# A change to a kernel

A Trainium2 kernel in Tile. Each change is traced through the code before it is run; then its result is given, and at the end why.

## The inputs

From the reference program:

~~~python
D_MODEL = 2048
BATCH = 1
SEQ = 256
DEPTH = 2
HEAD_DIM = 128
FOX_HEADS = D_MODEL // (2 * HEAD_DIM)
NSA_HEADS = D_MODEL // (2 * HEAD_DIM)
NSA_GROUP_SIZE = 4
NSA_KV_GROUPS = NSA_HEADS // NSA_GROUP_SIZE
FOX_W = FOX_HEADS * HEAD_DIM
NSA_W = NSA_HEADS * HEAD_DIM
NSA_KV_W = NSA_KV_GROUPS * HEAD_DIM
ROPE_DIM = HEAD_DIM // 4
ROPE_THETA = 500000.0
CMP_LEN = 32
CMP_STRIDE = 16
CMP_HIDDEN = 256
SLC_LEN = 64
SLC_TOP = 16
WINDOW = 512
FOX_Q_BLOCK = 128
NSA_Q_BLOCK = 64
FFN_HIDDEN = ((8 * D_MODEL + 3 * 256 - 1) // (3 * 256)) * 256
EPS = 1e-6
NEG_INF = -1e30
FORCE_SCORE = 1e6
IN_SIZES = [FOX_W, FOX_W, FOX_W, FOX_HEADS, NSA_W,
            NSA_KV_W, NSA_KV_W, NSA_KV_W, NSA_KV_W, NSA_KV_W, NSA_KV_W,
            NSA_HEADS * 3, D_MODEL, D_MODEL]
IN_W = sum(IN_SIZES)
kernel_name = "fox_nsa_parallel_hybrid"
_drawn_inputs = setup_inputs
def setup_inputs(seed: int = 0) -> dict:
    key = jax.random.key(seed)
    ks = jax.random.split(key, 24)
    f32 = jnp.float32
    def w(k, shape, fan_in):
        return jax.random.normal(k, shape, f32) * (fan_in ** -0.5)
    def gain(k):
        return 1.0 + 0.02 * jax.random.normal(k, (DEPTH, D_MODEL), f32)
    L = DEPTH
    return {
        "x": jax.random.normal(ks[0], (BATCH, SEQ, D_MODEL), f32),
        "norm_mix_pre": gain(ks[1]),
        "norm_mix_post": gain(ks[2]),
        "norm_ffn_pre": gain(ks[3]),
        "norm_ffn_post": gain(ks[4]),
        "w_in": w(ks[5], (L, D_MODEL, IN_W), D_MODEL),
        "fox_forget_bias": jax.random.uniform(ks[6], (L, FOX_HEADS), f32, 1.0, 4.0),
        "cmp_k_pe": 0.1 * jax.random.normal(ks[7], (L, CMP_LEN, HEAD_DIM), f32),
        "cmp_k_w1": w(ks[8], (L, CMP_LEN * HEAD_DIM, CMP_HIDDEN), CMP_LEN * HEAD_DIM),
        "cmp_k_w2": w(ks[9], (L, CMP_HIDDEN, HEAD_DIM), CMP_HIDDEN),
        "cmp_v_pe": 0.1 * jax.random.normal(ks[10], (L, CMP_LEN, HEAD_DIM), f32),
        "cmp_v_w1": w(ks[11], (L, CMP_LEN * HEAD_DIM, CMP_HIDDEN), CMP_LEN * HEAD_DIM),
        "cmp_v_w2": w(ks[12], (L, CMP_HIDDEN, HEAD_DIM), CMP_HIDDEN),
        "w_up_fox": w(ks[13], (L, FOX_W, D_MODEL), FOX_W),
        "w_up_nsa": w(ks[14], (L, NSA_W, D_MODEL), NSA_W),
        "w_out": w(ks[15], (L, D_MODEL, D_MODEL), D_MODEL),
        "w_ffn_gate": w(ks[16], (L, D_MODEL, FFN_HIDDEN), D_MODEL),
        "w_ffn_up": w(ks[17], (L, D_MODEL, FFN_HIDDEN), D_MODEL),
        "w_ffn_down": w(ks[18], (L, FFN_HIDDEN, D_MODEL), FFN_HIDDEN),
    }
def setup_inputs(seed=0):
    import zlib
    import numpy as np
    out = dict(_drawn_inputs(seed))
    spreads = {}
    factors = {'norm_ffn_post': 3.556, 'cmp_k_pe': 4.977}
    for name, (base, spread) in spreads.items():
        noise = np.random.default_rng([zlib.crc32(name.encode()), seed]).standard_normal(out[name].shape)
        drawn = base * np.exp(spread * noise) if base else spread * noise
        out[name] = __import__('jax').numpy.asarray(drawn.astype(out[name].dtype))
    for name, factor in factors.items():
        out[name] = (out[name] * factor).astype(out[name].dtype)
    return out
~~~

## The kernel

This version passes the check below. Parts that the changes do not touch are left out, as marked.

~~~python
import math
from collections import deque
from contextlib import ExitStack
import numpy as np
import concourse.bass as bass
import concourse.tile as tile
from concourse import mybir
from concourse._compat import with_exitstack
F32 = mybir.dt.float32
F32R = mybir.dt.float32r
BF16 = mybir.dt.bfloat16
I32 = mybir.dt.int32
AF = mybir.ActivationFunctionType
OP = mybir.AluOpType
AX = mybir.AxisListType
DEPTH, SEQ, DM = 2, 256, 2048
HD = 128
FH, NH, NG, HG = 8, 8, 2, 4
FOXW = FH * HD
FFN = 5632
IN_W = 9760
ROPE = 32
CL, CS, CHID = 32, 16, 256
NC = (SEQ - CL) // CS + 1
THETA = 500000.0
EPS = 1e-6
NEG = -1e30
SCALE = HD ** -0.5
C_FQ, C_FK, C_FV, C_FF = 0, 1024, 2048, 3072
C_NQ, C_NKC, C_NVC, C_NKS, C_NVS, C_NKW, C_NVW = 3080, 4104, 4360, 4616, 4872, 5128, 5384
C_NG, C_GF, C_GN = 5640, 5664, 7712
KT = DM // 128
FFN_PARTS = ((0, 5), (5, 11))
SEVEN = 2
SLOTS = 37
RAWS = 5
IDLE = (10, 1)
LAG = (3, 4)
SKEW = 6
KEPT = (1, 1)
ROOM_OUT = 10
REST = 2
ROOM_MIX = 16
ROOM_DOWN = 9
def host_consts():
    parts, at = [], {}
    pos = 0
    def put(name, a):
        nonlocal pos
        full = np.zeros((128, a.shape[1]), np.float32)
        full[: a.shape[0]] = a
        at[name] = (pos, a.shape[0], a.shape[1])
        parts.append(full)
        pos += a.shape[1]
    f = np.float32
    i = np.arange(128)
# ... lines 57 to 60 left out
    def table(p):
        ang = p.astype(f)[:, None] * inv[None, :]
        c, s = np.cos(ang).astype(f), np.sin(ang).astype(f)
        return np.concatenate([c, c], 1), np.concatenate([-s, s], 1)
# ... lines 65 to 85 left out
CONSTS, AT = host_consts()
@with_exitstack
def trunk(ctx: ExitStack, tc: tile.TileContext, I: dict, consts: bass.AP, out: bass.AP):
    nc = tc.nc
    cp = ctx.enter_context(tc.tile_pool(name="cp", bufs=1))
    sp = ctx.enter_context(tc.tile_pool(name="sp", bufs=2))
    rp = ctx.enter_context(tc.tile_pool(name="rp", bufs=RAWS))
    S = ctx.enter_context(tc.tile_pool(name="S", bufs=SLOTS))
    banks = [ctx.enter_context(tc.tile_pool(name=f"b{i}", bufs=1, space=bass.MemoryType.PSUM)) for i in range(8)]
    dp = ctx.enter_context(tc.tile_pool(name="dp", bufs=1, space=bass.MemoryType.DRAM))
    ctx.enter_context(tc.manual_schedule())
    act, dve, pool, pe = nc.scalar, nc.vector, nc.gpsimd, nc.tensor
    def slot(shape, dt, name):
        return S.tile(shape, dt, tag="s", name=name)
    stage = {}
    def open_stage(name):
        stage["guard"] = tc.tile_pool(name=name, bufs=2, side="right")
        stage["pool"] = stage["guard"].__enter__()
    def close_stage():
        stage.pop("guard").__exit__(None, None, None)
        del stage["pool"]
    def small(shape, dt, name, bufs=2):
        return sp.tile(shape, dt, tag=name, name=name, bufs=bufs)
    def staged(shape, dt, name, bufs=2):
        return stage["pool"].tile(shape, dt, tag=name, name=name, bufs=bufs)
    use = {"main": deque(range(4)), "side": deque(range(4, 8))}
    def bank(i, name):
        return banks[i].tile([128, 512], F32, tag="b", name=name)
    def next_bank(kind, name):
        i = use[kind].popleft()
        use[kind].append(i)
        return bank(i, name)
    def main_ps(name):
        return next_bank("main", name)
    def side_ps(name):
        return next_bank("side", name)
    def f32(ap):
        return ap.bitcast(F32)
    def copy(eng, o, i, scale=None):
        if eng is act:
            act.activation(o, i, AF.Copy, scale=1.0 if scale is None else scale)
        elif scale is None:
            dve.tensor_copy(o, i)
        else:
            dve.tensor_scalar(o, i, scale, None, op0=OP.mult)
    def split(hi, lo, src, scale=None):
        copy(act, hi, src, scale)
        if scale is None:
            dve.tensor_tensor(lo, src, f32(hi), op=OP.subtract)
        else:
            dve.scalar_tensor_tensor(lo, src, scale, f32(hi), op0=OP.mult, op1=OP.subtract)
    x_in = I["x"][0]
    def load_x(src, xs):
        for t in range(2):
            for i in range(2):
                nc.sync.dma_start(xs[t][i], src[t * 128:(t + 1) * 128, i * 1024:(i + 1) * 1024])
        return xs
    def x_tiles(t):
        return [slot([128, 1024], F32, f"x{t}{i}") for i in range(2)]
    gp = slot([128, 2, 128], F32, "gp")
    gst, pst = gp[:64, 0], gp[:, 1]
    ct = cp.tile([128, consts.shape[1]], F32, name="ct")
    junk = cp.tile([128, 512], BF16, name="junk")
    warm = cp.tile([128, 2], F32, name="warm")
    dve.memset(junk, 0.0)
    dve.memset(warm[:, 0:1], -0.5)
    def load_gains(k):
        v = I[("norm_mix_pre", "norm_ffn_pre")[k]]
        nc.scalar.dma_start(gst[k * 32:(k + 1) * 32, :], v.rearrange("l (k p) -> (l k) p", p=128))
    nc.sync.dma_start(ct[:, 0:128], consts[:, 0:128])
    load_gains(0)
    copy(act, warm[:, 1:2], warm[:, 0:1])
    def cst(name):
        o, r, n = AT[name]
        return ct[:r, o:o + n]
    ident, tri = cst("ident"), cst("tri")
    ones = tri[:, 127:128].to_broadcast([128, 128])
    fb = cp.tile([128, DEPTH, 8], F32, name="fb")
    identb = cp.tile([128, 128], BF16, name="identb")
    masks = cp.tile([128, 288], BF16, name="masks")
    rows = cst("rows")
    def late_gen():
        nc.scalar.dma_start(ct[:, 128:], consts[:, 128:])
        load_gains(1)
        for k, nm in enumerate(("cmp_k_pe", "cmp_v_pe")):
            nc.scalar.dma_start(pst[k * 64:(k + 1) * 64, :], I[nm].rearrange("l p d -> (l p) d"))
# ... lines 172 to 174 left out
        for _ in range(6):
# ... lines 176 to 184 left out
    gT = cp.tile([128, 64], F32, name="gT")
    peT = cp.tile([128, 128], F32, name="peT")
    units = []
    def stream(w, k0, nk, c0, n, per=2):
        ids = []
        for k in range(k0, k0 + nk, per):
            ids.append(len(units))
            units.append({"src": (w, k, c0), "per": per, "n": n})
        return ids
    st = {"raw": 0, "split": 0, "steps": None, "next": 2, "alive": 0, "seen": 0, "calls": 0}
    def emit_raw(i):
        u = units[i]
        (w, k, c0), per, n = u["src"], u["per"], u["n"]
        t = rp.tile([128, 1024], F32, tag="raw", name="raw")
        u["raw"] = t[:, :per * n].rearrange("p (k n) -> p k n", k=per)
        nc.sync.dma_start(u["raw"], w[k * 128:(k + per) * 128, c0:c0 + n].rearrange("(k p) n -> p k n", p=128))
    def split_sums(g, u):
        def parts(src):
            hi, lo = slot([128, 2, 512], F32R, "wh"), slot([128, 2, 512], F32R, "wl")
            copy(act, hi, src)
            return hi, lo
        def low(hi, lo, src):
            dve.tensor_tensor(lo, src, f32(hi), op=OP.subtract)
        rg, ru = g.pop("raw"), u.pop("raw")
        gh, gl = parts(rg)
        q = (slot if g.get("own") else staged)([128, 2, 512], F32R, "wq")
        copy(act, q[:, 0], ru[:, 1])
        low(gh, gl, rg)
# ... lines 213 to 221 left out
        low(yh, yl, rg)
        g["right"] = [(h[:, i], l[:, i]) for h, l, i in
                      ((gh, gl, 0), (gh, gl, 1), (q[:, 0:1], q[:, 1:2], 0), (yh, yl, 1),
                       (xh, xl, 0), (yh, yl, 0), (xh, xl, 1))]
    def split_unit(i):
        u = units[i]
        while st["raw"] < min(i + RAWS, len(units)):
            emit_raw(st["raw"])
            st["raw"] += 1
        if "block" in u:
            yield from split_sums(u, units[u["block"]])
            return
        hi = slot([128, u["per"], u["n"]], F32R, "wh")
        lo = slot([128, u["per"], u["n"]], F32R, "wl")
        split(hi, lo, u.pop("raw"))
        u["hi"], u["lo"] = hi, lo
    room = {"ahead": 4, "slots": 16, "slow": False}
    def budget(units_alive, ahead=4):
        room["slots"], room["ahead"] = 2 * units_alive, ahead
    def advance():
        if st["steps"] is None:
            st["steps"] = split_unit(st["split"])
        st["alive"] += st["next"]
        try:
            st["next"] = next(st["steps"])
        except StopIteration:
            st["split"] += 2 if "block" in units[st["split"]] else 1
            st["steps"], st["next"] = None, 3 if st["split"] < len(units) and units[st["split"]].get("own") else 2
    def ensure(i):
        st["seen"] = max(st["seen"], i + 1)
        until = min(st["seen"] + room["ahead"], len(units))
        st["calls"] += 1
        if room["slow"] and st["calls"] % 2:
            until = 0
        late = st["split"] <= i
        while st["split"] <= i:
            advance()
        for _ in range(2 - late if st["split"] < 24 else 1 - late):
            if st["split"] < until and st["alive"] + st["next"] <= room["slots"]:
                advance()
    def finish(i):
        u = units[i]
        st["alive"] -= 0 if u.get("second") else 7 if u.get("own") else 6 if "block" in u else 2
        units[i]["hi"] = units[i]["lo"] = units[i]["right"] = None
    side = deque()
    waiting = deque()
    width = {"n": 2}
    def step(g):
        try:
            next(g)
            return True
        except StopIteration:
            return False
    def pump(n=1):
        for _ in range(n):
            while len(side) < width["n"] and waiting:
                side.append(waiting.popleft())
            if not side:
                return
            g = side.popleft()
            if step(g):
                side.append(g)
    def drain():
        while side or waiting:
            pump()
    class Once:
        def __init__(self, g):
            self.g, self.have, self.over = g, set(), False
        def __iter__(self):
            return self
        def __next__(self):
            try:
                self.have.update((next(self.g) or "").split())
            except StopIteration:
                self.over = True
                raise
        def need(self, key):
            while str(key) not in self.have and not self.over:
                step(self)
    def part(ids, ps, lhs, u, j, t, n, before=None):
# ... lines 302 to 313 left out
    def first_part(ps, lhs, u):
        hi, lo = units[u]["hi"], units[u]["lo"]
        n = units[u]["n"]
        for k in range(2):
            for i in range(2):
                pe.matmul(ps[0][:, :n], lhs(0, k)[i], hi[:, k, :], start=k == 0 and i == 0, stop=False)
        for k in range(2):
            pe.matmul(ps[0][:, :n], lhs(0, k)[0], lo[:, k, :], start=False, stop=False)
    def chunk(ids, lhs, evac, before=None, skew=0, head=0, on_t0=None, beside=None,
              after=None):
        n = units[ids[0]]["n"]
        ps = [main_ps(f"acc{t}") for t in range(2)]
        groups, j = [], 0
        while j < len(ids):
            size = head if j == 0 and head else skew if skew and j == len(ids) - skew else 1
            groups.append(range(j, j + size))
            j += size
        for gi, g in enumerate(groups):
            for t in range(2):
                for j in g:
                    ensure(ids[j])
                    if ids[j] == 0 and t == 0:
                        first_part(ps, lhs, 0)
                    else:
                        part(ids, ps, lhs, ids[j], j, t, n, before)
                    if t:
                        finish(ids[j])
                        if beside is not None:
                            step(beside)
                        if after is not None:
                            after(j)
                    pump()
                if gi == len(groups) - 1:
                    evac(t, ps[t][:, :n])
                    if t == 0 and on_t0 is not None:
                        on_t0()
    def product(ps, left, right, first, last):
        (ah, al), (bh, bl) = left, right
        pe.matmul(ps, ah, bh, start=first, stop=False)
        pe.matmul(ps, ah, bl, start=False, stop=False)
        pe.matmul(ps, al, bh, start=False, stop=last)
    def square_chunk(pairs, lhs, sums, between, evac, before=None, together=True, load=None,
                     skew=0, on_t0=None, lead=0):
        use["side"] = deque([7, 6] if lead else [7])
        at = {1: 6, 5: 1, 6: 0, 7: 7, 2: 4, 4: 5, 3: 3, 8: 2} if lead else {1: 2, 5: 0, 6: 1, 7: 6, 2: 4, 4: 5, 3: 3}
        ps = {}
        begun, last = set(), len(pairs) - 1
        def acc(f):
            if f not in ps:
                ps[f] = bank(at[f], f"acc{f}")
            return ps[f]
# ... lines 365 to 388 left out
        def pair_steps(ps_):
            return [(p, i, t) for p in ps_ for i in range(2) for t in range(2)]
# ... lines 391 to 416 left out
        at[8] = 2
# ... lines 418 to 421 left out
    def transpose4(dst, srcs):
        for j, s in enumerate(srcs):
            pe.transpose(dst[:, j * 128:(j + 1) * 128], s, ident)
    def rstd_of(ss, name, scaled=False):
        a = small([128, 8], F32, "nw", 4)
        r = small([128, 2], F32, name, 4)
# ... lines 428 to 439 left out
    def rope(x, heads, cos, sin, rows=128):
        h = ROPE // 2
        ta = small([128, 8, ROPE], F32, "ropea", 1)
        tb = small([128, 8, ROPE], F32, "ropeb", 1)
        a, b = ta[:rows, :heads], tb[:rows, :heads]
        pool.tensor_tensor(a, x[:, :, 0:ROPE], cos[:, None, :].to_broadcast([rows, heads, ROPE]), op=OP.mult)
        pool.tensor_tensor(b[:, :, 0:h], x[:, :, h:ROPE],
                           sin[:, None, 0:h].to_broadcast([rows, heads, h]), op=OP.mult)
        pool.tensor_tensor(b[:, :, h:ROPE], x[:, :, 0:h],
                           sin[:, None, h:ROPE].to_broadcast([rows, heads, h]), op=OP.mult)
        pool.tensor_tensor(x[:, :, 0:ROPE], a, b, op=OP.add)
    def to_aT(aT, t, c, x, gcol, spread=False, quick=False):
# ... lines 452 to 460 left out
        src = [tps[j // size][:, j % size * 128:(j % size + 1) * 128] for j in range(4)]
# ... lines 462 to 465 left out
        aT[t][c] = a
    def start_gen(t, xs, aT, rs, gcol):
        ss = small([128, 4], F32, "ss", 4)
        def rows(c):
            return xs[t][c // 2][:, (c % 2) * 512:(c % 2) * 512 + 512]
# ... lines 471 to 480 left out
    def quarters(v):
        return [[i[:, k:k + 512] for i in v[t] for k in (0, 512)] for t in range(2)]
    def turn_gen(t, ys, ssy, xs, aT, rs, gcol, keep, prompt):
        ry = rstd_of(ssy, "ry")
        if not prompt:
            yield "ry"
        ss = small([128, 4], F32, "ss", 4)
        x = quarters(xs)[t]
        def add(c):
            dve.scalar_tensor_tensor(x[c], ys[t][c], ry[:, 0:1], x[c], op0=OP.mult, op1=OP.add)
        add(0)
        add(1)
        for _ in range(LAG[t]):
            yield "add"
        for c in range(4):
            if c < 2:
                add(c + 2)
            to_aT(aT, t, c, x[c], gcol)
            act.activation(junk, x[c], AF.Square, accum_out=ss[:, c:c + 1])
            yield str(c)
        for i in range(2):
            nc.sync.dma_start(keep[t * 128:(t + 1) * 128, i * 1024:(i + 1) * 1024], xs[t][i])
        for _ in range(KEPT[t]):
            yield "kept"
        rs[t] = rstd_of(ss, "rs", True)
        yield "rs"
    def end_gen(t, ys, ssy, xs):
        ry = rstd_of(ssy, "ry")
        x = quarters(xs)[t]
        def store(queue, c):
            queue.dma_start(out[0, t * 128:(t + 1) * 128, c * 512:(c + 1) * 512], x[c])
# ... lines 512 to 518 left out
        yield "end"
    def sum_evac(ys, ssy, gb, c, partial, place):
        v = slice((c % 2) * 512, (c % 2) * 512 + 512)
        def go(t, p):
            y = ys[t][c]
            if partial:
                dve.tensor_tensor(y, p, y, op=OP.add)
                p = y
            act.activation(junk, p, AF.Square, accum_out=ssy[t][:, c:c + 1])
            ys[t][c] = place(t) or y
            def times_gain():
                dve.tensor_tensor(ys[t][c], p, gb[c // 2][:, v], op=OP.mult)
            return times_gain
        return go
    def gather(ps, y, hu, partial):
        add = lambda o, a, b: dve.tensor_tensor(o, a, b, op=OP.add)
        if not partial:
            copy(act, y[0][0], ps[1])
            add(hu[:, 0], ps[6], y[0][0])
            add(y[1][0], ps[7], hu[:, 0])
            add(y[0][1], ps[5], hu[:, 0])
            add(y[1][1], ps[5], y[1][0])
            return
        copy(act, hu[:, 0], ps[1])
        add(y[0][0], ps[1], y[0][0])
        add(hu[:, 1], ps[6], hu[:, 0])
        add(hu[:, 0], ps[7], hu[:, 1])
        add(hu[:, 1], ps[5], hu[:, 1])
        add(y[1][0], y[1][0], hu[:, 0])
        add(hu[:, 0], ps[5], hu[:, 0])
        add(y[0][1], y[0][1], hu[:, 1])
        add(y[1][1], y[1][1], hu[:, 0])
    def gain_rows(v, gb):
        for i in range(2):
            nc.sync.dma_start(gb[i], bass.AP(tensor=v.tensor, offset=v.offset + i * 1024,
                                             ap=[[0, 128], [1, 1024]]))
        return gb
    def softmax(dst, src, nm, sm):
        act.activation(dst, src, AF.Exp, bias=nm, accum_out=sm)
    def pv(o, v, p, first, last):
        (vh, vl), (ph, pl) = v, p
        pe.matmul(o, vh, ph, start=first, stop=False)
        pe.matmul(o, vh, pl, start=False, stop=False)
        pe.matmul(o, vl, ph, start=False, stop=last)
    def qk(o, q, k, more):
        (qh, ql), (kh, kl) = q, k
        pe.matmul(o, qh, kh, start=True, stop=False)
        pe.matmul(o, qh, kl, start=False, stop=False)
        pe.matmul(o, ql, kh, start=False, stop=not more)
    def store_o(oT, h, o):
        if h % 2 == 0:
            oT[h // 2] = slot([128, 2, 2, 256], F32R, "oT")
        t = oT[h // 2]
        split(t[:, h % 2, 0, :], t[:, h % 2, 1, :], o[:, :256])
    def fox_head(L, h):
# ... lines 574 to 594 left out
        P = slot([128, 384], F32, "P")
# ... lines 596 to 604 left out
        PT = slot([128, 2, 384], F32R, "PT")
# ... lines 606 to 615 left out
    def nsa_scores(L, h, q):
# ... lines 617 to 631 left out
        P = slot([128, 800], F32, "nP")
# ... lines 633 to 635 left out
        for t, b, src, at, n in pieces:
# ... lines 637 to 642 left out
        for t, b, src, at, n in pieces:
            dve.tensor_scalar(P[:, at:at + n], P[:, at:at + n], nm[:, 3, t, b:b + 1], None, op0=OP.mult)
        return P
    def nsa_pair(L, h, rest):
        nq, nv, vc, oT = L["nq"], L["nv"], L["vc"], L["onsa"]
        g = h // HG
        for _ in range(rest):
# ... lines 650 to 656 left out
        P = []
# ... lines 658 to 663 left out
        PA = []
# ... lines 665 to 673 left out
        for j, (p, at) in enumerate([(p, at) for p in P for at in (768, 784)]):
            pe.transpose(tc_[:NC, j * 128:(j + 1) * 128], p[:, at:at + NC], ident)
        PB, PC = slot([128, 2, 512], F32R, "PB"), slot([128, 2, 512], F32R, "PC")
# ... lines 677 to 703 left out
        src = bass.AP(tensor=tp.tensor, offset=tp.offset,
                      ap=[list(tp.ap[0]), [1, CL], [256, NG], [CS, NC]])
# ... lines 706 to 748 left out
        for _ in range(4):
# ... lines 750 to 791 left out
    def gates_gen(L, l):
# ... lines 793 to 810 left out
        for _ in range(4):
# ... lines 812 to 816 left out
        C = staged([128, 2, 256], F32R, "C", 1)
# ... lines 818 to 825 left out
        yield
    def squares(left, right, k0, nk, own=False, skew=0, lead=0):
        ks = range(k0, k0 + nk, 2)
        pairs = [[None, None] for k in ks]
# ... lines 830 to 832 left out
        for p, i in order:
            w, col = (left, right)[i]
            pairs[p][i] = stream(w, ks[p], 2, col, 512)[0]
        for g, u in pairs[lead:lead + SEVEN]:
            units[g].update(block=u, own=own)
            units[u]["second"] = True
        return pairs
    def plan(l):
        w = I["w_in"][l]
        P = {}
# ... lines 843 to 859 left out
        w = I["w_out"][l]
        P["out"] = [squares((w, 0), (w, 512), 0, KT, True, 0, 2),
                    [stream(w, 0, KT, 512 * c, 512) for c in (2, 3)]]
        P["ffn"], P["down"] = [], []
        for c0, c1 in FFN_PARTS:
            for c in range(c0, c1):
                if c < 2:
                    a = stream(I["w_ffn_gate"][l], 0, KT, 512 * c, 512)
                    P["ffn"].append((a, stream(I["w_ffn_up"][l], 0, KT, 512 * c, 512)))
                    continue
                P["ffn"].append(squares((I["w_ffn_gate"][l], 512 * c), (I["w_ffn_up"][l], 512 * c), 0, KT))
            w, k0, nk = I["w_ffn_down"][l], 4 * c0, 4 * (c1 - c0)
            P["down"].append([squares((w, 1024 * i), (w, 1024 * i + 512), k0, nk, False, SKEW * i if c0 else 0) for i in range(2)])
# ... lines 873 to 875 left out
    def run_layer(l, P, aT, rs, turns, x_src, x_mid, x_next):
        def lhs_a(t, kt):
            a = aT[t][kt // 4]
            return a[:, kt % 4, 0, :], a[:, kt % 4, 1, :]
        def wait_a(t, kt):
            turns[t].need(kt // 4)
            if t and kt == 4:
                budget(8)
            if l == 0 and kt % 4 == 2 and kt < 12:
                turns[t].need(kt // 4 + 1)
        open_stage(f"mix{l}")
        L = {"bl": {}, "ch": {}, "onsa": {}, "ofox": {}, "ps": {}}
        L["kT"] = [staged([128, 2, 528], F32R, "kT") for g in range(NG)]
        nq = L["nq"] = [slot([128, 1024], F32, f"nq{t}") for t in range(2)]
        L["kcvc"] = slot([128, 2, 512], F32, "kcvc")
        L["kskw"] = slot([128, 2, 512], F32, "kskw")
        nv = L["nv"] = [slot([128, 2, 512], F32R, f"nv{t}") for t in range(2)]
        sg = L["sg"] = staged([128, 2, 32], F32, "sg")
        def nsa_evac(c):
            lo, hi = C_FF + 432 * c, C_FF + 432 * (c + 1)
            def go(t, p):
                turns[t].need("rs")
                eng = act if t == 0 else dve
                r = rs[t][:, 0:1]
                for nm, at, n in segs:
                    a, b = max(at, lo), min(at + n, hi)
                    if a >= b:
                        continue
                    src, o = p[:, a - lo:b - lo], slice(a - at, b - at)
                    if nm == "ff":
                        copy(eng, sg[:, t, 0:8][:, o], src, r)
                    elif nm == "ng":
                        copy(eng, sg[:, t, 8:32][:, o], src, r)
                    elif nm == "nq":
                        copy(eng, nq[t][:, o], src, rs[t][:, 1:2])
                    elif nm == "kc":
                        copy(eng, L["kcvc"][:, t, o], src, r)
                    elif nm in ("ks", "kw"):
                        k = 0 if nm == "ks" else 256
                        copy(eng, L["kskw"][:, t, k + o.start:k + o.stop], src, r)
                    else:
                        k = 0 if nm == "vs" else 256
                        o = slice(k + o.start, k + o.stop)
                        split(nv[t][:, 0, o], nv[t][:, 1, o], src, r)
            return go
        width["n"] = 2
        for i, (c, ids) in enumerate(P["nsa"]):
# ... lines 923 to 931 left out
            if i == 1:
                L["w2"] = staged([128, 2, 2, 128], F32, "w2", 1)
                for k, nm in enumerate(("cmp_k_w2", "cmp_v_w2")):
                    nc.scalar.dma_start(L["w2"][:, k], I[nm][l].rearrange("(k p) n -> p k n", p=128))
# ... lines 936 to 948 left out
        def fox_evac(c):
            o = slice((c % 2) * 512, (c % 2) * 512 + 512)
            def go(t, p):
                eng = act if t == 0 else dve
                if c < 2:
                    copy(eng, fq[t][:, o], p, rs[t][:, 1:2])
                elif c < 4:
                    copy(eng, fk[t][:, o], p, rs[t][:, 0:1])
                else:
                    v = fv[t][c - 4] = slot([128, 2, 512], F32R, "fv")
                    split(v[:, 0, :], v[:, 1, :], p, rs[t][:, 0:1])
            return go
# ... lines 961 to 972 left out
        def lhs_o(oT):
            def go(t, kt):
                o = oT[kt // 2][:, kt % 2]
                return o[:, 0, t * 128:(t + 1) * 128], o[:, 1, t * 128:(t + 1) * 128]
            return go
        def mix_gen(t, c, rest=0):
            for _ in range(rest):
                yield
            m = mix[t][c // 2][:, (c % 2) * 512:(c % 2) * 512 + 512]
            tp = side_ps("mT")
            transpose4(tp, [m[:, j * 128:(j + 1) * 128] for j in range(4)])
            a = slot([128, 4, 2, 128], F32R, "mixT")
            split(a[:, :, 0, :], a[:, :, 1, :], tp.rearrange("p (k t) -> p k t", k=4))
            mixT[t][c] = a
            yield "made"
        sums = {}
        def left_gen(c, rows, home):
            n = 2 * SEVEN
            full = slot([128, 2, n, 128], F32, "full")
            for t in range(2):
                a = rows[t][c]
                dve.tensor_tensor(full[:, t], f32(a[:, :n, 0, :]), f32(a[:, :n, 1, :]), op=OP.add)
                yield
            v = full.rearrange("p t (q k) n -> p t q k n", k=2)
            a11, a12, a21, a22 = v[:, 0, :, 0], v[:, 0, :, 1], v[:, 1, :, 0], v[:, 1, :, 1]
            sm = slot([128, 4, SEVEN, 128], F32, "sm")
            dve.tensor_tensor(sm[:, 0], a21, a22, op=OP.add)
            dve.tensor_tensor(sm[:, 1], sm[:, 0], a11, op=OP.subtract)
            yield
            dve.tensor_tensor(sm[:, 2], a11, a21, op=OP.subtract)
            dve.tensor_tensor(sm[:, 3], a12, sm[:, 1], op=OP.subtract)
            yield
            hi, lo = home([128, 4, SEVEN, 128], F32R, "smh"), home([128, 4, SEVEN, 128], F32R, "sml")
            split(hi, lo, sm)
            sums["hi"], sums["lo"] = hi, lo
            yield
        def left_sums(c, rows, home):
            for _ in left_gen(c, rows, home):
                pass
        def lhs_s(f, p):
            i = (5, 6, 7, 3).index(f)
            return sums["hi"][:, i, p, :], sums["lo"][:, i, p, :]
        for nm in ("n", "f"):
            if nm == "f":
                budget(8)
            for c in range(4):
                ga, ua = P[nm][c]
                sgc = [None, None]
                def gate_evac(t, p):
                    sgc[t] = staged([128, 512], F32, "sgc")
                    act.activation(sgc[t], p, AF.Sigmoid, scale=rs[t][:, 0:1])
                def up_evac(t, p):
                    m = mix[t][c // 2][:, (c % 2) * 512:(c % 2) * 512 + 512]
                    if nm == "n":
                        dve.tensor_tensor(m, p, sgc[t], op=OP.mult)
                    else:
                        dve.tensor_tensor(sgc[t], p, sgc[t], op=OP.mult)
                        dve.tensor_tensor(m, m, sgc[t], op=OP.add)
                chunk(ga, lhs_a, gate_evac)
                if nm == "f" and c == 3:
                    room["slots"], room["ahead"] = ROOM_MIX, 5
                if c == 0:
                    drain()
                    if nm == "n":
                        for h in range(FH):
                            waiting.append(fox_head(L, h))
                chunk(ua, lhs_o(L["onsa"] if nm == "n" else L["ofox"]), up_evac)
                if nm == "f":
                    made = [Once(mix_gen(t, c, REST * (c == 3))) for t in range(2)]
                    waiting.extend(made)
                    if c == 2:
                        lefts = Once(left_gen(1, mixT, slot))
                        waiting.append(lefts)
        close_stage()
        xs, gb = [None, None], [None, None]
        def load_gains(v, home):
            def go():
                gb[:] = [home([128, 1024], F32, "gb") for i in range(2)]
                gain_rows(v, gb)
            return go
        def load_rows(src, home):
            def go():
                xs[:] = [[home([128, 1024], F32, "x") for i in range(2)], x_tiles(1)]
                load_x(src, xs)
            return go
        def lhs_m(t, kt):
            a = mixT[t][kt // 4]
            return a[:, kt % 4, 0, :], a[:, kt % 4, 1, :]
        def wait_m(t, kt):
            if kt == 12:
                made[t].need("made")
        def y_rows():
            return [[slot([128, 1024], F32, f"yg{t}{i}") for i in range(2)] for t in range(2)]
        def tail(couples, lhs, yg, partial, wait, gen, loads, xs, gb, last=False, lead=0):
            ys = quarters(yg)
            ssy = [small([128, 4], F32, "ssy", 4) for t in range(2)]
            turns = [None, None]
            def turn(t):
                while left:
                    left.popleft()()
                turns[t] = Once(gen(t, ys, ssy[t], xs))
                waiting.append(turns[t])
                step(turns[t])
                room["slow"] = t == 0
            left, z = deque(), []
            def place(c):
                def of(t):
                    if last and t and c:
                        return bank((7, 6, 1)[c - 1], "yb")
                    if c == 3 and partial:
                        if not t:
                            z.append(slot([128, 2, 512], F32, "z"))
                        return z[0][:, t]
                return of
            for i in range(2):
                pieces = (2 * i, 2 * i + 1)
                if i:
                    room["ahead"] = 11
                if len(couples[i]) == 2:
                    if loads[i] is not None:
                        loads[i]()
                    for c in pieces:
                        ev = sum_evac(ys, ssy, gb, c, False, place(c))
                        chunk(couples[i][c % 2], lhs, lambda t, p: ev(t, p)(), skew=8 if c == 3 else 0,
                              before=None if c else wait, on_t0=(lambda: turn(0)) if c == 3 else None)
                        if not c:
                            drain()
                    continue
                def between(ps):
                    hu = (staged if partial else slot)([128, 2, 512], F32, "hu", *[1] * partial)
                    gather(ps, [ys[t][2 * i:2 * i + 2] for t in range(2)], hu, partial)
                ev2 = [sum_evac(ys, ssy, gb, c, True, place(c)) for c in pieces]
                def sums_of(t, right, p):
                    left.append(ev2[right](t, p))
                    if len(left) > 1:
                        left.popleft()()
                square_chunk(couples[i], lhs, lhs_s, between, sums_of, None if i else wait, False, loads[i],
                             *((SKEW, lambda: turn(0)) if i else (0, None, lead)))
                if not i:
                    left.popleft()()
                    drain()
            turn(1)
            turns[0].need("kept")
            return turns
        budget(ROOM_OUT, 8)
        aT2, rs2 = [[None] * 4, [None] * 4], [None, None]
        g2 = (2 + l) * 16
        lefts.need("end")
        def load_late():
            load_rows(x_src, slot)()
            room["slots"] = 19
        turns2 = tail(P["out"], lhs_m, y_rows(), False, wait_m,
                      lambda t, ys, ss, xs: turn_gen(t, ys, ss, xs, aT2, rs2, g2, x_mid, False),
                      (load_gains(I["norm_mix_post"][l], slot), load_late), xs, gb, lead=2)
        xs, gb = [None, None], [None, None]
        def lhs_a2(t, kt):
            a = aT2[t][kt // 4]
            return a[:, kt % 4, 0, :], a[:, kt % 4, 1, :]
        def wait_a2(t, kt):
            turns2[t].need(kt // 4)
        hT = [[None] * 11, [None] * 11]
        made = [None, None]
        open_stage(f"ffn{l}")
        late = []
        def h_gen(t, c, hb):
            tp = side_ps("hT")
            transpose4(tp, [hb[:, t, j * 128:(j + 1) * 128] for j in range(4)])
            a = slot([128, 4, 2, 128], F32R, "hT")
            split(a[:, :, 0, :], a[:, :, 1, :], tp.rearrange("p (k t) -> p k t", k=4))
            hT[t][c] = a
            yield "made"
        def made_of(c, hb):
            for t in range(2):
                made[t] = Once(h_gen(t, c, hb))
                late.append(made[t])
        def hand_on():
            waiting.extend(late)
            late.clear()
        rest = [None, None]
        p2 = [None, None]
        def powers(t):
            p2[t], rest[t] = staged([128, 1], F32, "p2"), staged([128, 1], F32, "rest")
            r = rs2[t][:, 0:1].bitcast(I32)
            dve.tensor_scalar(p2[t].bitcast(I32), r, 0x7F800000, None, op0=OP.bitwise_and)
            dve.tensor_scalar(rest[t].bitcast(I32), r, 0x007FFFFF, 0x3F800000, op0=OP.bitwise_and, op1=OP.bitwise_or)
        def spread():
            for _ in range(6):
                yield
            tp = side_ps("rb")
            for t in range(2):
                pe.transpose(tp[:, t * 128:(t + 1) * 128], p2[t].to_broadcast([128, 128]), ident)
            sums["rb"] = staged([128, 2, 128], F32, "rb", 1)
            dve.tensor_copy(sums["rb"], tp[:, 0:256].rearrange("p (t n) -> p t n", t=2))
            yield "rb"
        def alike(have, j):
            if j < 4 or j % 2:
                return
            have.need("rb")
            rb = sums["rb"]
            for c, t in [(c, t) for c in range(j // 2 - 1 if j > 4 else 0, j // 2) for t in range(2)]:
                a = aT2[t][c].rearrange("p k s n -> p (k s) n")
                dve.tensor_tensor(a, f32(a), rb[:, t:t + 1, :].to_broadcast([128, 8, 128]), op=OP.mult)
        def one(shape, dt, name):
            return staged(shape, dt, name, 1)
        (a0, a1), (b0, b1) = FFN_PARTS
        def ffn(c):
            hb = staged([128, 2, 512], F32, "hb")
            c0, c1 = FFN_PARTS[c >= b0]
            if c >= 2:
                room["slots"] = SLOTS - 9 - (4 if c0 else 0) - 2 * (c - c0)
            if c < 2:
                ga, ua = P["ffn"][c]
                scale = rest if c else rs2
                def gate_evac(t, p):
                    if c == 0:
                        turns2[t].need("rs")
                        powers(t)
                    act.activation(hb[:, t], p, AF.Silu, scale=scale[t][:, 0:1])
                def up_evac(t, p):
                    dve.scalar_tensor_tensor(hb[:, t], p, scale[t][:, 0:1], hb[:, t], op0=OP.mult, op1=OP.mult)
                if c:
                    chunk(ga, lhs_a2, gate_evac)
                    left_sums(0, aT2, one)
                    chunk(ua, lhs_a2, up_evac)
                else:
                    chunk(ga, lhs_a2, gate_evac, before=wait_a2, head=8)
                    drain()
                    budget(8, 8)
                    have = Once(spread())
                    waiting.append(have)
                    chunk(ua, lhs_a2, up_evac, after=lambda j: alike(have, j))
                    alike(have, 8)
                made_of(c, hb)
                if c == 0:
                    hand_on()
                return
            hu = staged([128, 2, 512], F32, "hu", 1)
            def between(ps):
                copy(act, hb[:, 0], ps[1])
                dve.tensor_tensor(hu[:, 1], ps[6], hb[:, 0], op=OP.add)
                dve.tensor_tensor(hb[:, 1], ps[7], hu[:, 1], op=OP.add)
                dve.tensor_tensor(hu[:, 0], ps[5], hu[:, 1], op=OP.add)
                dve.tensor_tensor(hu[:, 1], ps[5], hb[:, 1], op=OP.add)
                hand_on()
                if c == c1 - 1:
                    left_sums(c0, hT, one)
            def evac(t, right, p):
                o = (hu if right else hb)[:, t]
                dve.tensor_tensor(o, p, o, op=OP.add)
                if right:
                    dve.scalar_tensor_tensor(hb[:, t], o, rest[t][:, 0:1], hb[:, t], op0=OP.mult, op1=OP.mult)
                else:
                    act.activation(o, o, AF.Silu, scale=rest[t][:, 0:1])
            square_chunk(P["ffn"][c], lhs_a2, lhs_s, between, evac, together=c not in (b0, b1 - 1))
            made_of(c, hb)
        def lhs_h(c0):
            def go(t, kt):
                a = hT[t][c0 + kt // 4]
                return a[:, kt % 4, 0, :], a[:, kt % 4, 1, :]
            return go
        def wait_h(c0, c1):
            def go(t, kt):
                if kt == 4 * (c1 - c0 - 1):
                    made[t].need("made")
            return go
        for c in range(a0, a1):
            ffn(c)
        hand_on()
        yg = y_rows()
        for i in range(2):
            def cols(t, right):
                return yg[t][i][:, 512 * right:512 * right + 512]
            def between(ps):
                gather(ps, [[cols(t, right) for right in range(2)] for t in range(2)],
                       staged([128, 2, 512], F32, "hu", 1), False)
                if i:
                    left_sums(0, aT2, one)
            def evac(t, right, p):
                dve.tensor_tensor(cols(t, right), p, cols(t, right), op=OP.add)
            room["slots"] = 14 if i else 16
            square_chunk(P["down"][0][i], lhs_h(a0), lhs_s, between, evac, None if i else wait_h(a0, a1), False)
        drain()
        for c in range(b0, b1):
            ffn(c)
        hand_on()
        def free(tag):
            return lambda shape, dt, name: staged(shape, dt, tag)
        loads = load_gains(I["norm_ffn_post"][l], free("hb")), load_rows(x_mid, free("wq"))
        budget(ROOM_DOWN, 8)
        if l + 1 < DEPTH:
            aT3, rs3 = [[None] * 4, [None] * 4], [None, None]
            g3 = (l + 1) * 16
            turns3 = tail(P["down"][1], lhs_h(b0), yg, True, wait_h(b0, b1),
                          lambda t, ys, ss, xs: turn_gen(t, ys, ss, xs, aT3, rs3, g3, x_next, True),
                          loads, xs, gb)
            close_stage()
            return aT3, rs3, turns3
        tail(P["down"][1], lhs_h(b0), yg, True, wait_h(b0, b1), end_gen, loads, xs, gb, True)
        drain()
        close_stage()
# ... lines 1273 to 1275 left out
    def load_first(t, c):
        o = (c % 2) * 512
        nc.sync.dma_start(x_first[t][c // 2][:, o:o + 512], x_in[t * 128:(t + 1) * 128, c * 512:(c + 1) * 512])
    def load_raw():
        emit_raw(st["raw"])
        st["raw"] += 1
# ... lines 1282 to 1287 left out
    def idle(n):
        for _ in range(n):
            pe.matmul(zeros, junk[:, 0:128], junk, start=True, stop=True)
    idle(IDLE[0])
    def gains():
        pe.transpose(zeros[:, 0:32], gst[:32], ident[:32, :32])
        dve.tensor_copy(gT[:, 0:32], zeros[:, 0:32])
        idle(IDLE[1])
    aT, rs = [[None] * 4, [None] * 4], [None, None]
    turns = [Once(start_gen(t, x_first, aT, rs, 0)) for t in range(2)]
    waiting.extend(turns)
    waiting.append(late_gen())
    x_keep = [dp.tile([SEQ, DM], F32, name=f"xk{i}") for i in range(3)]
    src = x_in
    for l in range(DEPTH):
        aT, rs, turns = run_layer(l, plans[l], aT, rs, turns, src, x_keep[2 * l], x_keep[1] if l == 0 else None)
        src = x_keep[1]
_INS = ["x", "norm_mix_pre", "norm_mix_post", "norm_ffn_pre", "norm_ffn_post", "w_in", "fox_forget_bias",
        "cmp_k_pe", "cmp_k_w1", "cmp_k_w2", "cmp_v_pe", "cmp_v_w1", "cmp_v_w2",
        "w_up_fox", "w_up_nsa", "w_out", "w_ffn_gate", "w_ffn_up", "w_ffn_down"]
def kernel(**inputs):
# ... lines 1309 to 1312 left out
    for name in _INS:
        a = np.ascontiguousarray(inputs[name])
        arrays[f"in_{name}"] = a
        aps[name] = nc.dram_tensor(f"in_{name}", a.shape, mybir.dt.from_np(a.dtype), kind="ExternalInput").ap()
    arrays["consts"] = CONSTS
    consts = nc.dram_tensor("consts", CONSTS.shape, F32, kind="ExternalInput").ap()
    out = nc.dram_tensor("out", (1, SEQ, DM), F32, kind="ExternalOutput").ap()
# ... lines 1320 to 1324 left out
~~~

## The check

Each version is built for the chip and then run in the instruction-level simulator with its race detector on. The run must end, and the outputs must be finite and agree with the reference within bounds. A version can fail by a data race, a semaphore race, a deadlock, NaN or inf, wrong values, a read of memory that it has not written, or a refusal by the build. The simulator fills memory that was never written with NaN and refuses most reads of bytes that still belong to an earlier tile. Tile gives a tile its slot at its first write; tiles of one tag take their slots in the order in which the code first writes them, while other ready work may be reordered; a deadlock over slots is found when the kernel is built.

## Change 1, to the kernel above

~~~diff
--- before.py
+++ after.py
@@ -39,6 +39,7 @@
 SKEW = 6
 KEPT = (1, 1)
 ROOM_OUT = 10
+ROOM_LATE = 22
 REST = 2
 ROOM_MIX = 16
 ROOM_DOWN = 9
@@ -1044,15 +1045,20 @@
                         lefts = Once(left_gen(1, mixT, slot))
                         waiting.append(lefts)
         close_stage()
+        open_stage(f"ffn{l}")
+        def one(shape, dt, name):
+            return staged(shape, dt, name, 1)
+        def tagged(tag, bufs=2):
+            return lambda shape, dt, name: staged(shape, dt, tag, bufs)
         xs, gb = [None, None], [None, None]
         def load_gains(v, home):
             def go():
                 gb[:] = [home([128, 1024], F32, "gb") for i in range(2)]
                 gain_rows(v, gb)
             return go
-        def load_rows(src, home):
+        def load_rows(src, home, home1=slot):
             def go():
-                xs[:] = [[home([128, 1024], F32, "x") for i in range(2)], x_tiles(1)]
+                xs[:] = [[h([128, 1024], F32, "x") for i in range(2)] for h in (home, home1)]
                 load_x(src, xs)
             return go
         def lhs_m(t, kt):
@@ -1099,7 +1105,7 @@
                             drain()
                     continue
                 def between(ps):
-                    hu = (staged if partial else slot)([128, 2, 512], F32, "hu", *[1] * partial)
+                    hu = one([128, 2, 512], F32, "hu")
                     gather(ps, [ys[t][2 * i:2 * i + 2] for t in range(2)], hu, partial)
                 ev2 = [sum_evac(ys, ssy, gb, c, True, place(c)) for c in pieces]
                 def sums_of(t, right, p):
@@ -1119,11 +1125,11 @@
         g2 = (2 + l) * 16
         lefts.need("end")
         def load_late():
-            load_rows(x_src, slot)()
-            room["slots"] = 19
+            load_rows(x_src, tagged("wq"))()
+            room["slots"] = ROOM_LATE
         turns2 = tail(P["out"], lhs_m, y_rows(), False, wait_m,
-                      lambda t, ys, ss, xs: turn_gen(t, ys, ss, xs, aT2, rs2, g2, x_mid, False),
-                      (load_gains(I["norm_mix_post"][l], slot), load_late), xs, gb, lead=2)
+                      lambda t, ys, ss, xs: turn_gen(t, ys, ss, xs, aT2, rs2, g2, x_mid, True),
+                      (load_gains(I["norm_mix_post"][l], tagged("hb")), load_late), xs, gb, lead=2)
         xs, gb = [None, None], [None, None]
         def lhs_a2(t, kt):
             a = aT2[t][kt // 4]
@@ -1132,18 +1138,21 @@
             turns2[t].need(kt // 4)
         hT = [[None] * 11, [None] * 11]
         made = [None, None]
-        open_stage(f"ffn{l}")
         late = []
-        def h_gen(t, c, hb):
+        def h_gen(t, c, hb, first, rest):
+            if first is not None:
+                first(t)
+            for _ in range(rest):
+                yield
             tp = side_ps("hT")
             transpose4(tp, [hb[:, t, j * 128:(j + 1) * 128] for j in range(4)])
             a = slot([128, 4, 2, 128], F32R, "hT")
             split(a[:, :, 0, :], a[:, :, 1, :], tp.rearrange("p (k t) -> p k t", k=4))
             hT[t][c] = a
             yield "made"
-        def made_of(c, hb):
+        def made_of(c, hb, first=None, rest=0):
             for t in range(2):
-                made[t] = Once(h_gen(t, c, hb))
+                made[t] = Once(h_gen(t, c, hb, first, rest))
                 late.append(made[t])
         def hand_on():
             waiting.extend(late)
@@ -1172,8 +1181,6 @@
             for c, t in [(c, t) for c in range(j // 2 - 1 if j > 4 else 0, j // 2) for t in range(2)]:
                 a = aT2[t][c].rearrange("p k s n -> p (k s) n")
                 dve.tensor_tensor(a, f32(a), rb[:, t:t + 1, :].to_broadcast([128, 8, 128]), op=OP.mult)
-        def one(shape, dt, name):
-            return staged(shape, dt, name, 1)
         (a0, a1), (b0, b1) = FFN_PARTS
         def ffn(c):
             hb = staged([128, 2, 512], F32, "hb")
@@ -1202,7 +1209,7 @@
                     waiting.append(have)
                     chunk(ua, lhs_a2, up_evac, after=lambda j: alike(have, j))
                     alike(have, 8)
-                made_of(c, hb)
+                made_of(c, hb, None, 0 if c else 3)
                 if c == 0:
                     hand_on()
                 return
@@ -1219,12 +1226,12 @@
             def evac(t, right, p):
                 o = (hu if right else hb)[:, t]
                 dve.tensor_tensor(o, p, o, op=OP.add)
-                if right:
-                    dve.scalar_tensor_tensor(hb[:, t], o, rest[t][:, 0:1], hb[:, t], op0=OP.mult, op1=OP.mult)
-                else:
+                if not right:
                     act.activation(o, o, AF.Silu, scale=rest[t][:, 0:1])
+            def hidden(t):
+                dve.scalar_tensor_tensor(hb[:, t], hu[:, t], rest[t][:, 0:1], hb[:, t], op0=OP.mult, op1=OP.mult)
             square_chunk(P["ffn"][c], lhs_a2, lhs_s, between, evac, together=c not in (b0, b1 - 1))
-            made_of(c, hb)
+            made_of(c, hb, hidden, 1)
         def lhs_h(c0):
             def go(t, kt):
                 a = hT[t][c0 + kt // 4]
@@ -1255,9 +1262,7 @@
         for c in range(b0, b1):
             ffn(c)
         hand_on()
-        def free(tag):
-            return lambda shape, dt, name: staged(shape, dt, tag)
-        loads = load_gains(I["norm_ffn_post"][l], free("hb")), load_rows(x_mid, free("wq"))
+        loads = load_gains(I["norm_ffn_post"][l], tagged("hb")), load_rows(x_mid, tagged("wq"))
         budget(ROOM_DOWN, 8)
         if l + 1 < DEPTH:
             aT3, rs3 = [[None] * 4, [None] * 4], [None, None]
~~~

### Trace

1. The hunks, in order.
- `ROOM_LATE = 22` is added.
- `open_stage(f"ffn{l}")` moves ahead of the `w_out` tail. `one` moves up, and `tagged` replaces `free`.
- `load_rows` gains `home1=slot` in place of `x_tiles(1)`.
- In `tail`, `hu` always comes from `one(..., "hu")`, which is stage tag `hu` with bufs 1.
- `load_late` puts row 0 of x on tag `wq`, and `room["slots"]` goes from 19 to 22. The gains go on tag `hb`. `turn_gen` gets prompt True.
- `h_gen` and `made_of` gain `first` and `rest`. `made_of(c, hb, None, 0 if c else 3)` serves c < 2.
- For c >= 2 the last multiply leaves `evac` and becomes `hidden(t)`, passed as `made_of(c, hb, hidden, 1)`.
- `loads` uses `tagged`.

2. Opening the stage early: is a stage already open, or is a name missing? `close_stage()` for `mix{l}` stands directly above, and `open_stage` then fills `stage["pool"]` again. The old `open_stage` after the tail is removed, so one open meets one close. `one` calls `staged`, which reads `stage["pool"]` when called, and this is now the ffn stage. The ffn tags keep their sizes: `hb`, `wq` and `hu` tiles are 2*512*4 = 4096 bytes, and a gain or x tile is 1024*4 = 4096 bytes. No tag grows, and the mix and ffn stages are still not open together.

3. `tagged("hb")` for the gains: are the two buffers free again before `ffn(0)`? Two `gb` tiles fill the two slots of `hb`. Their readers are the `times_gain` calls. The deferred ones run through `left.popleft()()` in `sums_of` or right after `square_chunk`, the others directly in `ev(t, p)()`, all before `tail` returns. `ffn(0)` first writes its `hb` in `gate_evac`, which is later. The readers come first, so the reuse closes.

4. `tagged("wq")` for x row 0: two tiles fill two `wq` slots. Their readers are the `add` calls, `to_aT`, the squares and the store to `keep`. The next `wq` write is in `split_sums` for units that are not `own`. The `P["out"]` blocks are `own=True` and take `slot`. The next candidates are the c = 2 units. `P["ffn"][0]` and `[1]` are plain streams of 8 units each for gate and for up, so 32 units separate w_out from the first block, well beyond a lookahead of 8 or 11. The turns finish their reads during `ffn(0)` at the latest: `wait_a2` needs the four pieces and `drain()` ends the generators. That closes.

5. Slots in the late part of w_out: is 22 too many? With `SEVEN = 2`, `full` and `sm` are 4*2*128*4 = 4096 bytes, so they fit the common slot. After the square pair the holders are `mixT` 8, `yg` 4 and x row 1 with 2, which makes 14. 14 + 22 = 36 of 37. The earlier arrangement held 8 + 4 + 2 gains + 4 x + 19 = 37. While `smh` and `sml` still live there could be two more, but unit tiles reach 22 only as splits advance. The exact peak depends on `square_chunk`, which is partly left out, so it is not decided here.

6. Prompt True: `if not prompt: yield "ry"` is skipped, so the first two adds come in the first step. In `turn`, pending gains are flushed before `Once(gen(...))` is stepped, so `ys[t][c]` is written before `add` reads it. This closes.

7. `h_gen` parameter `rest`: does it hide the list that `hidden` needs? `hidden` is defined in `ffn` and resolves `rest` to the list in `run_layer`. The parameter exists only inside `h_gen`. For c < 2, `first` is None. Nothing is wrong with the names.

8. `hidden` operands: `hb[:, t]` and `hu[:, t]` are SBUF, and `rest[t][:, 0:1]` is a per-partition scalar in SBUF. This is legal on VectorE, with all operands starting at partition 0. `evac` for right still adds into `hu[:, t]`, and left leaves Silu in `hb[:, t]`. The arithmetic is the same as before; only the time of the multiply, and with it of its read of `hu`, changes.

9. When does `hidden` run? `made_of` appends the generators to `late`. They reach `waiting` only through `hand_on()`, and no step happens before that, because `Once` is lazy and `pump` draws only from `side` and `waiting`. The printed `need("made")` on them is in `wait_h`, used only by the down products. By hand for `FFN_PARTS[0] = (0, 5)`:
- c = 0: handed on at once, `first` None.
- c = 1: stays in `late`, `first` None.
- c = 2: `hu` tile A gets the single slot of tag `hu` once the earlier `hu` of w_out is over. `between` ends with `hand_on()`, which releases c = 1. The evacs add into A. `made_of(2, hb, hidden, 1)` leaves two generators in `late`, and neither `hidden` has been issued.
- c = 3: `hu = staged([128, 2, 512], F32, "hu", 1)` is tile B, of the same tag with one buffer. `square_chunk` calls `between`, whose second line is `dve.tensor_tensor(hu[:, 1], ps[6], hb[:, 0], op=OP.add)`, the first write of B. `hand_on()` comes only after three more writes to B.

10. Could A be released before that write of B? A's remaining readers are `hidden(0)` and `hidden(1)` of c = 2. They are issued by pumps after the `hand_on()` of c = 3. A release waits for all accessors, so B's first write waits for the two `hidden` reads. Those are VectorE instructions issued behind B's first write under `tc.manual_schedule()`, and the Trainium skill says VectorE is strict FIFO. The cycle is B's write, then A's release, then `hidden`, then behind B's write on the same engine. Left-out lines of `square_chunk` do not hold `late` or `made`; only `between` calls `hand_on`, after the writes.

11. Does the two-buffer `hb` hide this? c = 2 holds one `hb` and c = 3 the other, so `hb` is fine. The single `hu` is what blocks. Before the change `evac` read `hu` within the same c, so A was finished before B began.

12. Remaining places. c = 4 repeats the cycle. Before the down product, `hand_on()` precedes its `between`, but `wait_h` needs "made" only at `kt == 4 * (c1 - c0 - 1)`, so that alone does not order that reuse. `c = 6..10` repeat the cycle. `loads` with `home1=slot` gives row 1 two slots, as `x_tiles(1)` did.

13. Weighing: steps 2 to 8 close, and the slot margin of step 5 is only possible trouble. The reuse of the one-buffer `hu` at `ffn(3)` of layer 0 fails on every order of the printed code. The forecast is a slot deadlock found when the kernel is built.

Verdict before the run: it deadlocks (chance of passing: 4 in 100).

### Result

The version deadlocked.

~~~text
DeadlockException: Deadlock detected!
Tile hu_7187 (needed by I-7268, InstTensorTensor from kernel.py::1219) is waiting for a slot of tag 'hu' (without tag= or offset=, a tile's tag is its name) of pool 'ffn0' (bufs=1); all of that tag's slots are held by hu_6840.
Tile raw_7285 (needed by I-7286, InstDMACopy from kernel.py::201) is waiting for a slot of tag 'raw' (without tag= or offset=, a tile's tag is its name) of pool 'rp' (bufs=5); all of that tag's slots are held by raw_7201, raw_7214, raw_7252, raw_7261, raw_7272.
If the tiles on a line above must be live at the same time, raise bufs= for their tag or give some of them another tag.
  line 1325, in kernel: with tile.TileContext(nc) as tc:
~~~

## Trying a fix

Step 10 found this. The message's `hu_6840`, the only slot of tag `hu` in `ffn0` (bufs=1), is A; `hu_7187` is B, and I-7268 at line 1219 is B's first write. `hidden` must be issued before that write. The five full `raw` slots likely follow.

~~~diff
--- before.py
+++ after.py
@@ -1155,4 +1155,6 @@
                 made[t] = Once(h_gen(t, c, hb, first, rest))
                 late.append(made[t])
+                if first is not None:
+                    step(made[t])
         def hand_on():
             waiting.extend(late)
~~~

`made_of` now steps each new generator once, so `hidden(t)` is issued after all evacs of its `ffn(c)` and before the next `hu` write; the `yield` from `rest` 1 keeps the transposes until `hand_on()`. Their pump timing then matches the earlier kernel, and no buffer is added. The risk left is the slot margin of step 5 and code left out of `square_chunk`; w_out of layer 0 was already passed in slot order, so it weighs little. Chance of passing: 87 in 100.

The patched version passed the check.

The run confirms that issuing both `hidden` reads before `made_of` returns removes the slot cycle; the patched version was not run on a chip. It cures the fault and keeps the multiply out of `evac`, but gives up deferring it past `hand_on()`. "steps each new generator once" is too wide: for c = 0 and 1 `first` is None and no step is taken. The run gives no peak for step 5.

## Why change 1 failed

The rule is slot reuse: a tile's slot passes on only after its last access, here a read, so on a one-buffer tag, where `tc.manual_schedule()` keeps the code's order, that access must not be issued behind the first write of the tag's next tile on one in-order engine. `tc.manual_schedule()` keeps the code's order, and the Trainium skill describes VectorE's queue as strict FIFO. Before the change `evac` itself issued the last read of `hu`, so no later square chunk could write the next tile ahead of it.

On a chip. The build stops while the instructions are being ordered, so no program exists and nothing reaches a chip.

The trace in hindsight. Steps 9 and 10 decided it, and the cause they give is the real one.

False details:
- Step 9, "only after three more writes to B": two more, `hu[:, 0]` and `hu[:, 1]`; the first of the three instructions in between writes `hb[:, 1]`.
- Step 10, "only `between` calls `hand_on`": c = 0 and the lines after both `ffn` loops call it too. For c = 3 the point holds.
- Step 7, "The parameter exists only inside `h_gen`": `made_of` has `rest` too. `hidden` still resolves to the list.

Step 5 rested on left-out lines of `square_chunk`. The failing build does not settle its slot count, but the patched version keeps that placement and `ROOM_LATE` and passed the check.

To carry over. When the last read of a tile from a one-buffer tag moves into deferred work, check that this work does not stand behind the first write of the tag's next tile in an in-order engine's queue, directly or through something that it waits for. Issuing it before that write is one sure way.
